# A change to a kernel

A Trainium2 kernel in raw Bass. Each change is traced through the code before it is run; then its result is given, and at the end why.

## The inputs

From the reference program:

~~~python
D_MODEL = 1024
BATCH = 1
SEQ = 512
DEPTH = 1
DEC_BATCH = 8
DEC_SEQ = 1
PAST_LEN = 2048
PAGE_SIZE = 128
DA_HEADS = D_MODEL // 256
DA_QK = 64
DA_V = 2 * DA_QK
DA_QCOLS = DA_HEADS * 2 * DA_QK
DA_COLS = 2 * DA_QCOLS + DA_HEADS * DA_V
DA_SCALE = DA_QK ** -0.5
RW_DIM = D_MODEL // 2
RW_HEAD = 64
RW_HEADS = RW_DIM // RW_HEAD
RW_W_LORA = 64
RW_A_LORA = 64
RW_G_LORA = 128
RW_PROJ = 3 * RW_DIM + RW_W_LORA + RW_A_LORA + RW_G_LORA
RW_GN_EPS = 64e-5
IN_COLS = DA_COLS + RW_PROJ
MIX_WIDTH = DA_HEADS * DA_V + RW_DIM
D_FF = ((8 * D_MODEL // 3 + 127) // 128) * 128
ROPE_THETA = 10000.0
QBLOCK = 128
ALPHA = (2 * DEPTH) ** 0.25
BETA = (8 * DEPTH) ** -0.25
LN_EPS = 1e-5
NEG = -1e30
kernel_name = 'hymba_diffattn_rwkv7_macaron_deepnorm_step'
~~~

The reference program's inputs, by name, type and shape:

~~~text
x_prompt: float32 [1, 512, 1024]
x_sample: float32 [8, 1, 1024]
cache_k: float32 [1, 160, 128, 4, 128]
cache_v: float32 [1, 160, 128, 4, 128]
state_wkv: float32 [1, 8, 8, 64, 64]
state_shift: float32 [1, 8, 1, 1792]
page_table: int32 [8, 16]
ffa_w_gu: float32 [1, 1024, 5632]
ffa_w_down: float32 [1, 2816, 1024]
ffb_w_gu: float32 [1, 1024, 5632]
ffb_w_down: float32 [1, 2816, 1024]
ln1_g: float32 [1, 1024]
ln1_b: float32 [1, 1024]
ln2_g: float32 [1, 1024]
ln2_b: float32 [1, 1024]
ln3_g: float32 [1, 1024]
ln3_b: float32 [1, 1024]
w_in: float32 [1, 1024, 3328]
w_out: float32 [1, 1024, 1024]
da_lq1: float32 [1, 64]
da_lk1: float32 [1, 64]
da_lq2: float32 [1, 64]
da_lk2: float32 [1, 64]
da_subln_g: float32 [1, 128]
rw_mu: float32 [1, 1792]
rw_w0: float32 [1, 512]
rw_w2: float32 [1, 64, 512]
rw_a0: float32 [1, 512]
rw_a2: float32 [1, 64, 512]
rw_g2: float32 [1, 128, 512]
rw_k_k: float32 [1, 512]
rw_k_a: float32 [1, 512]
rw_r_k: float32 [1, 8, 64]
rw_lnx_g: float32 [1, 512]
rw_lnx_b: float32 [1, 512]
~~~

## The kernel

This version passes the check below. Parts that the changes do not touch are left out, as marked.

~~~python
import math
import numpy as np
import concourse.bass as bass
from concourse import mybir
from contextlib import ExitStack
P = 128
D_MODEL, SEQ, DEC = 1024, 512, 8
TOK = SEQ + DEC
HALF = TOK // 2
DC = D_MODEL // P
D_FF = 2816
FC = D_FF // P
# ... lines 13 to 25 left out
CH = 64
# ... lines 27 to 32 left out
C_STRICT, C_INCL, C_LOW1, C_UNIT = (P * 4 + CH * n for n in range(4))
# ... lines 34 to 36 left out
L_CAUSAL, L_ROWS, L_PICK, L_SIGN = 0, P, P + 64, P + 96
NLATE = L_SIGN + 2
# ... lines 39 to 47 left out
    def __init__(self, body, times, before=None, ring=(1, 3, 2, 0), ring0=None):
# ... lines 49 to 56 left out
        self.used0 = [a + b for a, b in zip(before.used0, before.all_used)] if before else [0] * 4
# ... lines 58 to 80 left out
        self.used0 = [a + b for a, b in zip(before.used0, before.all_used)]
# ... lines 82 to 92 left out
PAIR_BODY = [(0, DC, (0, 1), True, True), (0, DC, (2, 3), True, True)]
# ... lines 94 to 98 left out
def layer(nc, x_in, gu_a, down_a, w_in, w_out, gu_b, down_b, consts, vecs, lams, lora, g2,
# ... lines 100 to 103 left out
    LATE_RING = (2, 3, 0, 1)
    def feed_forward(u, up, pair0):
        sevens, downs, before = [], [], up
        for n, at, body in zip(GROUPS, GROUP_AT, DOWN_BODY):
# ... lines 108 to 117 left out
    outp = Product(PAIR_BODY[::-1], 2, inp_tail, LATE_RING)
    up_b = Product(PAIR_BODY, PLAIN[1] // 2, outp, LATE_RING)
    sevens_b, downs_b = feed_forward(1, up_b, FC - PLAIN[0])
    STAGES = (up_a, *(x for two in zip(sevens_a, downs_a) for x in two), inp_head, inp, inp_tail, outp, up_b,
              *(x for two in zip(sevens_b, downs_b) for x in two))
    hi_dram = nc.dram_tensor("trunk_hi", (P, DC, TOK), f32, kind="Internal").ap()
    lo_dram = nc.dram_tensor("trunk_lo", (P, DC, TOK), f32, kind="Internal").ap()
    gates_dram = nc.dram_tensor("early_gates", (4, P, TOK), f32, kind="Internal").ap()
    ctx = ExitStack()
    with ctx:
        def sb(name, shape, dt=f32, to=ctx):
            return to.enter_context(nc.sbuf_tensor(name, shape, dt))
# ... lines 130 to 134 left out
        XH = sb("x_hi", [P, DC, TOK], f32r, trunk)
        XL = sb("x_lo", [P, DC, TOK], f32r, trunk)
        RAW = [sb(f"weights_raw{n}", [P, DC, 2 * P], f32, trunk) for n in range(2)]
        OPEN_HI, OPEN_LO = (sb(n, [P, 8, 4 * P], f32r, trunk) for n in ("weights_hi", "weights_lo"))
        WH, WL = ([x[:, 2 * n:2 * n + 2, :].rearrange("p a (k n) -> p (a k) n", n=P) for n in range(4)] for x in (OPEN_HI, OPEN_LO))
        SUMS = [sb("summed_weights0", [P, 4, 4 * P], f32, trunk)]
        trunk.close()
        mixing = ExitStack()
# ... lines 143 to 149 stand in the diff
        LATE = sb("late_constants", [P, NLATE], f32, mixing)
        MASKS = LATE[:, L_CAUSAL:L_CAUSAL + P].bitcast(mybir.dt.bfloat16)
        CW, WO, SM8 = (sb(n, [P, w], f32, mixing) for n, w in (("weight_columns", 64), ("own_weights", 64), ("own_values", 32)))
        AT = sb("weights_turned", [P, 4, SEQ], f32, mixing)
        PR = [[sb(f"map{m}{u}", [P, SEQ], f32, mixing)[:, :] for m in range(2)] for u in range(2)]
        TT, MT, RKT, PT, TKK, TV = (
            [sb(f"{n}{u}", [P, 2, 256], f32, mixing)[:, :, :] for u in range(2)]
            for n in ("t_turned", "m_turned", "rk_turned", "inverse_turned", "tokens_k", "tokens_v"))
# ... lines 158 to 164 stand in the diff
        MEAN = sb("mean_weights", [P, P])
        EPS = sb("epsilons", [P, 6])
        COS, SIN = Y[:, 0, :], Y[:, 1, :]
        ffn = ExitStack()
        HH = sb("hidden_hi", [P, max(GROUPS), TOK], f32r, ffn)
        HL = sb("hidden_lo", [P, max(GROUPS), TOK], f32r, ffn)
# ... lines 171 to 177 left out
        for to, tile in ((WH, MORE_HI), (WL, MORE_LO)):
# ... lines 179 to 181 left out
        MIXED = sb("mixed_parts", [P, IN_CHUNKS, TOK], f32r, mixed)
        sb("mixed_gap", [P, NCONST + RING_GROUPS * GROUP * 512 + 4 * P], f32, mixed)
        MIXED_EARLY = sb("mixed_early", [P, 4, TOK], f32r, mixed)
        mixed.close()
        PROJ = sb("projected", [P, IN_CHUNKS, TOK])
        CONST = sb("constants", [P, NCONST])
# ... lines 188 to 195 stand in the diff
            def __getitem__(self, at):
# ... lines 197 to 203 stand in the diff
        KEPT, KEPT_KA = sb("kept_share", [P, RC]), sb("kept_key", [P, 4])
        TABLE = sb("page_ids", [1, DEC * PAGES], i32)
        SM = sb("decode_small", [P, 16])
        QZ = sb("query_columns", [P, DA_HEADS, DEC, 32])
# ... lines 208 to 211 left out
        LAMV = FA[0]
# ... lines 213 to 222 left out
        acc_free = [sem(f"acc_free{n}") for n in range(4)]
# ... lines 224 to 255 left out
        def slab_room(act, pr, i, k):
# ... lines 257 to 262 left out
            if pr is outp and i == 0:
                act.wait_ge(slab_used, outp.slab0)
# ... lines 265 to 281 left out
        def multiply_slab(pe, pr, i, k, hi, lo, ready=None, order=None, inside=None, part=None):
# ... lines 283 to 285 left out
            if begins:
                wait_from_one(pe, acc_free[s], pr.set_uses(i, k))
# ... lines 288 to 302 left out
        def multiply_woven(pe, slabs, seq, hi, lo, ready, begun=None):
            order, seen = begun or ([], {})
            for n, (k, t) in enumerate(seq):
# ... lines 306 to 308 left out
                if k not in seen:
                    seen[k] = 0
                    pe.wait_ge(split_lo, pr.slab(i, b) + 1)
                    wait_from_one(pe, acc_free[s], pr.set_uses(i, b))
# ... lines 313 to 369 left out
        def x_sum_vector(dve, u, n):
# ... lines 371 to 373 left out
            if n == 0:
                ins = nc.vector.tensor_tensor(out, x_part(0, 0), x_part(0, 1), ALU.subtract)
            elif n == 1:
                dve.wait_ge(g("x_steps"), x_step(u, "sum", 0))
                ins = nc.vector.scalar_tensor_tensor(out=out, in0=XS[:, 0, :, :], scalar=-1.0, in1=x_part(4, 1),
                                                     op0=ALU.mult, op1=ALU.subtract)
            elif n == 2:
                ins = nc.vector.tensor_tensor(out, x_part(4, 1), x_part(0, 1), ALU.subtract)
            else:
                dve.wait_ge(g("x_steps"), x_step(u, "sum", 1))
                ins = nc.vector.scalar_tensor_tensor(out=out, in0=XS[:, 1, :, :], scalar=-1.0, in1=x_part(4, 0),
# ... lines 385 to 393 left out
        def plain_silu_scalar(act, up, i, k):
            act.wait_ge(slab_used, up.slab(i, k) + 1)
            if i:
                act.wait_ge(acc_free[2 + k], up.set_uses(i - 1, k + 2) + 1)
            nc.scalar.activation(halves(SCR[:, k, :]), accv(k), ACT.Silu).then_inc(acc_free[k], 1)
        def plain_high_scalar(act, up, i, c):
            act.wait_ge(acc_free[2 + c], up.set_uses(i, c + 2) + 1)
            nc.scalar.activation(HH[:, 2 * i + c, :], SCR[:, 2 + c, :], ACT.Copy).then_inc(h_hi, 1)
        def plain_hidden_vector(dve, up, i, c):
            dve.wait_ge(acc_free[c], up.set_uses(i, c) + 1)
            dve.wait_ge(slab_used, up.slab(i, c + 2) + 1)
            nc.vector.tensor_tensor(halves(SCR[:, 2 + c, :]), halves(SCR[:, c, :]), accv(2 + c), ALU.mult).then_inc(acc_free[2 + c], 1)
# ... lines 406 to 458 left out
        def sevens_tensor(pe, u, sv, begins):
            for j in range(sv.pairs):
                for which in sv.ORDER:
# ... lines 462 to 464 left out
                    if j == 0:
                        s = BANK_OF[which] // 2
                        pe.wait_ge(acc_free[s], sv.used0[s])
# ... lines 468 to 572 left out
        def down_added_vector(dve, down, i, k, begins):
# ... lines 574 to 576 left out
            if begins:
                nc.vector.scalar_tensor_tensor(out=halves(Y[:, c, :]), in0=halves(Y[:, c, :]), scalar=2 * ALPHA, in1=accv(s),
                                               op0=ALU.mult, op1=ALU.add).then_inc(acc_free[s], 1)
            else:
                nc.vector.tensor_tensor(halves(Y[:, c, :]), accv(s), halves(Y[:, c, :]), ALU.add).then_inc(acc_free[s], 1)
# ... lines 582 to 713 left out
        def centred(eng, n, c):
            if c < 4:
                eng.wait_ge(g("early_centred"), 4 * n + c + 1)
            else:
                eng.wait_ge(acc_free[last_set(n, c)], NORMED[n].set_uses(1, last_slab(n, c)) + 1)
# ... lines 719 to 746 left out
        def was_summed(eng, n, c):
            pr = NORMED[n]
            eng.wait_ge(acc_free[pr.body[c // 2][2][c % 2]], pr.set_uses(0, c) + 1)
# ... lines 750 to 762 left out
        def late_centre_vector(dve, n, c):
# ... lines 764 to 766 left out
            nc.vector.tensor_tensor(halves(Y[:, c, :]), accv(s), halves(Y[:, c, :]), ALU.add).then_inc(acc_free[s], 1)
        def last_centred(eng, n, h):
            if h:
                eng.wait_ge(acc_free[last_set(n, DC - 1)], NORMED[n].set_uses(1, last_slab(n, DC - 1)) + 1)
            else:
                eng.wait_ge(g("last_half_centred"), n + 1)
        def last_centre_vector(dve, n, h):
# ... lines 774 to 776 left out
            if h:
                dve.wait_ge(slab_used, NORMED[n].slab(1, last_slab(n, DC - 1)) + 1)
                nc.vector.tensor_tensor(out, acc[s][:, h, 0:HALF], out, ALU.add).then_inc(acc_free[s], 1)
# ... lines 780 to 820 left out
        def last_slab_tensor(pe, pr, n, hi, lo):
# ... lines 822 to 825 left out
            if begins:
                wait_from_one(pe, acc_free[s], pr.set_uses(1, k))
# ... lines 828 to 872 left out
        def out_vector(dve, pr, n, coef, following=None):
            for k in range(pr.slabs):
# ... lines 875 to 877 left out
                nc.vector.tensor_tensor(halves(Y[:, k, :]), accv(s), halves(Y[:, k, :]), ALU.add).then_inc(acc_free[s], 1)
# ... lines 879 to 1044 left out
        def multiply_halved(pe, pr, n):
# ... lines 1046 to 1048 left out
            def matmul(k, c, h, m):
                w, x = ((WH, XH), (WL, XH), (WH, XL))[m]
                s = pr.body[k // 2][2][k % 2]
                return nc.tensor.matmul(acc[s][:, h, 0:HALF], w[pr.slot(0, k)][:, c, :], x[:, c, HALF * h:HALF * h + HALF],
                                        start=c == 0 and m == 0, stop=c == DC - 1 and m == 2)
            def high(k, c, h):
                if c == 0:
                    s = pr.body[k // 2][2][k % 2]
                    pe.wait_ge(split_lo, pr.slab(0, k) + 1)
                    wait_from_one(pe, acc_free[s], pr.set_uses(0, k))
# ... lines 1059 to 1119 left out
        def projected(eng):
            for s in range(2):
                eng.wait_ge(acc_free[s], outp.used0[s])
# ... lines 1123 to 1135 left out
            pr, i, k = slab_of(j)
            return pr.set_uses(i, k) + 1
        def projected_chunk(eng, c):
            j = CHUNK.index(c)
            eng.wait_ge(acc_free[slab_set(j)], slab_drains(j))
# ... lines 1141 to 1149 stand in the diff
                jobs.append((name, reader, banks))
            def add_opening(*names):
                for name in names:
                    add(name, *(("s",) if name[0].startswith("tok") else ("v", 2)))
            for two, before, nxt in (((0, 1), (), (2, 3)), ((2, 3), (0, 1), ())):
# ... lines 1155 to 1165 stand in the diff
                    add(("bonus", i), "v", 2)
                if before:
                    add(("sums", before[0]), "s")
                for l in range(N_LEVELS):
# ... lines 1170 to 1231 left out
        reads, at, holds = {"v": 0, "s": 0}, 0, [None] * 4
# ... lines 1233 to 1243 left out
        def was_taken(eng, name):
            eng.wait_ge(g("bank_read_" + READER[name]), READS[name])
        def full(eng, name):
            eng.wait_ge(g("bank_full"), JOB_AT[name] + 1)
        def ring_free(pe, name):
            assert JOBS[begun["pe"]][0] == name, (name, JOBS[begun["pe"]])
            begun["pe"] += 1
            for last in sorted(BEFORE[name], key=JOB_AT.get):
                was_taken(pe, last)
        def ring_full(mm):
            mm.then_inc(g("bank_full"), 1)
        def take(eng, name):
            begun[READER[name]] += 1
            assert begun[READER[name]] == READS[name], name
            full(eng, name)
        def was_read(ins, name):
            ins.then_inc(g("bank_read_" + READER[name]), 1)
        def one(name):
            return bank(FIRST_BANK[name])
        def two_banks(name):
            return acc[FIRST_BANK[name] // 2]
        def wide(name):
            return two_banks(name)[:, :, 0:HALF]
        def heads(t):
            return t.rearrange("p h (j n) -> p h j n", n=CH)
# ... lines 1269 to 1272 left out
        def masked(c):
            return const(c, CH).unsqueeze(1).unsqueeze(1).broadcast_to([P, 2, 4, CH])
# ... lines 1275 to 1296 left out
        def half_lora_tensor(i, h):
            for part in range(2):
                rows = slice(64 * part, 64 * part + 64)
# ... lines 1300 to 1308 left out
        def half_free(pe, j):
            if j == 12:
                pe.wait_ge(acc_free[2], inp.used0[2])
# ... lines 1312 to 1363 left out
        def decays_scalar(act, i):
# ... lines 1365 to 1367 left out
            nc.scalar.activation(STEP[:, i, 2, :], LW[:, SEQ:TOK], ACT.Exp, scale=-KAPPA)
# ... lines 1369 to 1371 left out
        def exponents_vector(dve, i):
            dve.wait_ge(g("gates"), i + 1)
            then = lambda ins: dve_then(dve, ins)
            for c in range(NCH):
                at = slice(CH * c, CH * c + CH)
# ... lines 1377 to 1385 left out
        def scan_vector(dve, i, half):
            dve.wait_ge(g("gates"), i + 1)
            for c in range(4 * half, 4 * half + 4):
                at = slice(CH * c, CH * c + CH)
# ... lines 1390 to 1401 left out
        def keys_taken_vector(dve, i):
            name = ("inv_keys", i)
            dve.wait_ge(g("step_columns"), i)
            take(dve, name)
            was_read(nc.vector.scalar_tensor_tensor(out=halves(KN), in0=halves(pj(16 + i)), scalar=pv(i, 2), in1=wide(name),
                                                    op0=ALU.mult, op1=ALU.mult), name)
        def products_pool(pool, i):
            u = i % 2
            was_taken(pool, ("inv_keys", i))
# ... lines 1411 to 1417 stand in the diff
        def keys_vector(dve, i):
            dve.wait_ge(g("keys_normed"), i + 1)
            then = lambda ins: dve_then(dve, ins)
            then(nc.vector.tensor_scalar(KN, KN, 1e-12, None, ALU.max))
# ... lines 1422 to 1425 left out
        def features_vector(dve, i):
            dve.wait_ge(g("decays"), i + 1)
            u = i % 2
            nc.vector.tensor_tensor(FA[u][:, :], KN[:, 0:SEQ], CUM[:, 0:SEQ], ALU.mult)
            nc.vector.tensor_tensor(FB[u][:, :], AG[:, 0:SEQ], LW[:, 0:SEQ], ALU.mult)
            nc.vector.tensor_tensor(FK[u][:, :], PROJ[:, 16 + i, 0:SEQ], LW[:, 0:SEQ], ALU.mult).then_inc(g("features"), 1)
        def features_pool(pool, i):
            pool.wait_ge(g("decays"), i + 1)
            was_shifted(pool, 12 + i)
            pool.tensor_tensor(FR[i][:, :], PROJ[:, 12 + i, 0:SEQ], E1[:, 0:SEQ], ALU.mult).then_inc(g("r_weighted"), 1)
            pool.wait_ge(g("features"), i + 1)
            pool.tensor_copy(STEP[:, i, 0, :], KN[:, SEQ:TOK])
            pool.tensor_copy(STEP[:, i, 1, :], AG[:, SEQ:TOK]).then_inc(g("step_columns"), 1)
# ... lines 1439 to 1462 left out
        def drain_scalar(act, j):
# ... lines 1464 to 1466 left out
            if c < 12:
                nc.scalar.activation(halves(pj(c)), accv(s), ACT.Copy, scale=SCALE if c < DA_HEADS else 1.0)\
                    .then_inc(acc_free[s], 1)
# ... lines 1470 to 1473 left out
        def shift_vector(dve, j):
# ... lines 1475 to 1480 left out
            nc.vector.scalar_tensor_tensor(out=out[:, HALF:HALF + 1], in0=raw[:, 0, HALF - 1:HALF], scalar=mu,
                                           in1=out[:, HALF:HALF + 1], op0=ALU.mult, op1=ALU.add).then_inc(acc_free[s], 1)
            nc.vector.tensor_tensor(out[:, SEQ:TOK], out[:, SEQ:TOK], SHIFT[:, c - 12, :], ALU.add).then_inc(g("shifted"), 1)
# ... lines 1484 to 1499 left out
        def input_tensor(pe):
            pe_groups = 0
            for j in range(N_IN):
# ... lines 1503 to 1516 left out
                if j >= 10:
                    if j == 10:
                        pe.wait_ge(acc_free[3], inp.used0[3])
# ... lines 1520 to 1625 left out
        def decode_query_vector(dve):
            dve.wait_ge(g("roped"), 4)
            dve.wait_ge(g("query_cleared"), 1)
            for m in range(2):
                rows = slice(64 * m, 64 * m + 64)
                for h in range(DA_HEADS):
                    nc.vector.tensor_copy(QZ[rows, h, :, :].rearrange("p b c -> p (b c)")[:, m:m + 34 * 7 + 1:34].unsqueeze(2),
                                          PROJ[rows, h, SEQ:TOK].unsqueeze(2)).then_inc(g("query_set"), 1)
# ... lines 1634 to 1652 left out
        def decode_logits_scalar(act, q):
            act.wait_ge(g("pages_used"), DEC * (q + 1))
            if q == QUARTERS - 1:
                act.wait_ge(g("features"), 4)
# ... lines 1657 to 1726 left out
        def decode_own_vector(dve):
# ... lines 1728 to 1731 left out
            for s in range(2):
                ins = nc.vector.tensor_tensor(out[:, :, :, s], new[:, :, :, s], own[:, :, :, s, s], ALU.mult)
# ... lines 1734 to 1778 left out
        def attention_logits_tensor(pe, t, a, b):
            if logits_at(t, a, b):
# ... lines 1781 to 1786 left out
                for m in range(2):
                    rows = slice(64 * m, 64 * m + 64)
# ... lines 1789 to 1842 left out
        def spread(pe, name, lhs, rhs):
            ring_free(pe, name)
            for j in range(4):
                for h, p in ((0, 0), (1, 1), (0, 1), (1, 0)):
                    rows, cols = slice(64 * h, 64 * h + 64), slice(P * j + 64 * p, P * j + 64 * p + 64)
# ... lines 1848 to 1853 stand in the diff
                for r, q in ((0, 0), (1, 1), (0, 1), (1, 0)):
                    rows, cols = slice(64 * r, 64 * r + 64), slice(P * k + 64 * q, P * k + 64 * q + 64)
                    mm = nc.tensor.matmul(two_banks(name)[64 * q:64 * q + 64, r, 64 * k:64 * k + 64], flat(lhs)[rows, cols],
                                          flat(rhs)[rows, cols], start=True, stop=True)
            ring_full(mm)
        def crossed_both(pe, name, lhs, both):
            ring_free(pe, name)
            for k in range(4):
                for r, q in ((0, 0), (1, 1), (0, 1), (1, 0)):
                    rows, cols = slice(64 * r, 64 * r + 64), slice(P * k + 64 * q, P * k + 64 * q + 64)
                    mm = nc.tensor.matmul(side_by_side(name)[64 * q:64 * q + 64, r, :, 64 * k:64 * k + 64], flat(lhs)[rows, cols],
                                          both[rows, :, cols], start=True, stop=True)
            ring_full(mm)
        def gather_both(pe, name, lhs, both):
            ring_free(pe, name)
            for j in range(4):
                for p, h in ((0, 0), (1, 1), (0, 1), (1, 0)):
                    rows, cols = slice(64 * p, 64 * p + 64), slice(64 * j, 64 * j + 64)
                    mm = nc.tensor.matmul(side_by_side(name)[64 * h:64 * h + 64, p, :, cols], lhs[rows, h, cols],
                                          both[rows, :, 256 * h + 64 * j:256 * h + 64 * j + 64], start=True, stop=True)
            ring_full(mm)
        def side_by_side(name):
            return two_banks(name)[:, :, :].rearrange("p q (t m) -> p q t m", t=2)
        def crossing(name, t=0):
            return side_by_side(name)[:, :, t, :].rearrange("p q (k n) -> p q k n", n=CH)
        def gather(pe, name, *terms):
            ring_free(pe, name)
            for j in range(4):
                cols = slice(64 * j, 64 * j + 64)
                for n, (lhs, rhs) in enumerate(terms):
                    for p, h in ((0, 0), (1, 1), (0, 1), (1, 0)):
                        rows = slice(64 * p, 64 * p + 64)
                        mm = nc.tensor.matmul(two_banks(name)[64 * h:64 * h + 64, p, cols], lhs[rows, h, cols], rhs[rows, h, cols],
                                              start=n == 0, stop=n == len(terms) - 1)
            ring_full(mm)
        def turned(pe, name, src):
            ring_free(pe, name)
            for j in range(4):
                mm = nc.tensor.transpose(one(name)[:, P * j:P * j + P], src[:, P * j:P * j + P], const(C_ID))
            ring_full(mm)
        def turned_crossed(pe, name, src):
            ring_free(pe, name)
# ... lines 1896 to 1913 left out
        decode = Groups()
        LEVEL_GROUPS = ((0, 0, 0, 0, 0, 0, 0, 0, 0, 0), (0, 1, 1, 1, 1, 1, 1, 1, 1, 1))
        def ring_sum(pe, name, weights, x):
            ring_free(pe, name)
            ring_full(summed_tensor(two_banks(name), weights, x))
        def centered_tensor(pe, i):
            was_taken(pe, ("late", i))
            was_taken(pe, ("out", i))
# ... lines 1922 to 1926 left out
        def sums_tensor(pe, two):
            for i in two:
                was_taken(pe, ("centered", i))
            ring_free(pe, ("sums", two[0]))
            ring_full(folded_tensor(one(("sums", two[0])), GS))
        def inverse_tensor(pe, i):
            pe.wait_ge(g("group_inverse"), i // 2 + 1)
            ring_free(pe, ("inv", i))
            ring_full(unfolded_tensor(two_banks(("inv", i)), i % 2, GROUP_STAT))
        def keys_inverse_tensor(pe, i):
            pe.wait_ge(g("keys_inverse"), 1)
            ring_free(pe, ("inv_keys", i))
            ring_full(unfolded_tensor(two_banks(("inv_keys", i)), i - 2, KEYS_INVERSE))
# ... lines 1940 to 1943 left out
        def step_tensor(pe, i, part):
# ... lines 1945 to 1948 left out
            ring_free(pe, name)
            ring_full(nc.tensor.matmul(one(name), const(C_HEAD), VB if part == 1 else PD, start=True, stop=True))
        def opened_tensor(pe, name):
            kind, i = name
            u = i % 2
# ... lines 1954 to 1981 stand in the diff
            decode(pe)
            for i in before:
                bonus_tensor(pe, i)
            decode(pe)
            sums_tensor(pe, before)
        def levels_tensor(pe, two, before, nxt):
            a, b = two
            for l in range(N_LEVELS):
                for i in two:
# ... lines 1991 to 1997 stand in the diff
                    turned(pe, ("PT", l, i), flat(PP[i % 2]))
                if before and l in (1, 2):
                    gate_tensor(pe, before[l - 1])
                if before and l in (0, 1):
                    inverse_tensor(pe, before[l])
                for n, i in enumerate(two):
                    u = i % 2
                    attention_logits_tensor(pe, 2 * l + n, a, b)
                    decode(pe)
                    if nxt and l == 2 and n == 0:
                        keys_inverse_tensor(pe, nxt[0])
                    was_taken(pe, ("Y", l, i))
                    was_taken(pe, ("PT", l, i))
                    crossed(pe, ("Z", l, i), PT[u], YY[u])
                    attention_turn_tensor(pe, 2 * l + n, a, b)
                    decode(pe, LEVEL_GROUPS[a // 2][2 * l + n])
                if l == 1:
                    step_tensor(pe, a, 0)
                    step_tensor(pe, a, 1)
                if l == 3:
                    step_tensor(pe, a, 2)
# ... lines 2019 to 2025 stand in the diff
                was_taken(pe, ("Z", N_LEVELS - 1, i))
                turned(pe, ("PT", N_LEVELS, i), flat(PP[i % 2]))
            step_tensor(pe, b, 0)
            step_tensor(pe, b, 1)
            attention_turn_tensor(pe, 10, a, b)
            decode(pe)
            if nxt:
                keys_inverse_tensor(pe, nxt[1])
            for i in two:
                was_taken(pe, ("PT", N_LEVELS, i))
                was_taken(pe, ("tokA", i))
                was_taken(pe, ("UV", i))
                crossed_both(pe, ("W+U", i), PT[i % 2], YA[i % 2])
            attention_turn_tensor(pe, 11, a, b)
            decode(pe)
# ... lines 2041 to 2047 stand in the diff
                u = i % 2
                was_taken(pe, ("W+U", i))
                gather(pe, ("D", i), (TB[u], MT[u]), (TKK[u], TV[u]))
            decode(pe)
            if not nxt:
                rms_tensor(pe)
            for i in two:
                u = i % 2
                gather(pe, ("out", i), (MT[u], RBT[u]), (TV[u], RKT[u]))
        def chain_tensor(pe, two, nxt):
            a, b = two
            for n in range(1, NCH):
                for i in two:
                    u = i % 2
                    name = ("S", n, i)
                    was_taken(pe, ("S", n - 1, i) if n > 1 else ("D", i))
                    ring_free(pe, name)
                    for h in range(2):
                        rows = slice(64 * h, 64 * h + 64)
                        mm = nc.tensor.matmul(one(name)[rows, 0:CH], flat(PP[u])[rows, CH * n:CH * n + CH], state(i, n)[rows, :],
                                              start=True, stop=True)
                    ring_full(mm)
                if not nxt and n < 6:
                    decode(pe)
# ... lines 2072 to 2076 left out
                if nxt:
                    for name in OPENED_AT[n]:
                        opened_tensor(pe, name)
                    if n >= 5:
                        decode_weights_tensor(pe, n - 5)
                elif n in (1, 2):
                    gate_tensor(pe, n + 1)
                elif n == 4:
                    for i in range(2):
                        rms_spread_tensor(pe, i)
                elif n in (5, 6):
                    bonus_tensor(pe, n - 3)
            if nxt:
                for name in OPENED_AT["before"]:
                    opened_tensor(pe, name)
# ... lines 2092 to 2094 left out
            for i in two:
                name = ("late", i)
                was_taken(pe, ("BW+RW", i))
                ring_free(pe, name)
                for n in range(1, NCH):
                    for h in range(2):
                        rows = slice(64 * h, 64 * h + 64)
                        mm = nc.tensor.matmul(one(name)[rows, CH * n:CH * n + CH], state(i, n)[rows, :],
                                              FR[i][rows, CH * n:CH * n + CH], start=True, stop=True)
                ring_full(mm)
# ... lines 2105 to 2115 stand in the diff
            chain_tensor(pe, (a, b), nxt)
        def last_tensor(pe):
            begun = ([], {})
            def part(seq):
                multiply_woven(pe, [(outp, 0, k) for k in range(4)], seq, MH, ML, (g("mix_ready"), 0), begun)
# ... lines 2121 to 2132 left out
            was_taken(pe, ("inv", 3))
            two_slabs(2, (4, 5, 0, 1, 2, 3))
            part(woven(4, [6, 7], 2))
        def copy_out(act, name, out, src, scale=1.0):
            take(act, name)
            was_read(nc.scalar.activation(out, src, ACT.Copy, scale=scale), name)
        def centered_scalar(act, i):
            name, u = ("centered", i), i % 2
            take(act, name)
            nc.scalar.activation(halves(OT[u][:, :]), wide(name), ACT.Copy)
            was_read(nc.scalar.activation(halves(GS[u]), wide(name), ACT.Square), name)
        def sums_scalar(act, i):
            name = ("sums", i)
            take(act, name)
            was_read(nc.scalar.activation(GROUP_STAT, one(name)[:, 0:HALF], ACT.Sqrt, bias=EPS[:, 3:4], scale=1.0 / 64), name)
        def token_scalar(act, name):
            n, i = name
            out = {"tokA": TA, "tokB": TB, "tokK": TKK, "tokV": TV}[n][i % 2]
            copy_out(act, name, heads(out), one(name).rearrange("p (j h n) -> p h j n", j=4, h=2))
        def opening_scalar(act, two, before):
            if not before:
                for i in two:
                    for n in ("tokA", "tokB", "tokK", "tokV"):
# ... lines 2156 to 2186 left out
        def solve_scalar(act, two, nxt):
# ... lines 2188 to 2195 left out
            for i in two:
                name = ("W+U", i)
                take(act, name)
                nc.scalar.activation(by_parity(flat(TT[i % 2])), crossing(name, 1), ACT.Copy).then_inc(g("w_out"), 1)
# ... lines 2200 to 2226 left out
        def phase_scalar(act, a, b, before, nxt):
            two = (a, b)
            if not before:
                projected(act)
                act.wait_ge(g("spilled"), 32)
                act.dma_start(LATE[:, :], consts[:, NCONST:NCONST + NLATE]).then_inc(g("late_in"), 16)
# ... lines 2233 to 2271 left out
        def step_begin_pool(pool, i):
# ... lines 2273 to 2279 left out
            pool.tensor_tensor(by_request(VB), UNIT, per_key(PROJ[:, 20 + i, SEQ:TOK]), ALU.mult).then_inc(g("step_terms"), 1)
            pool.wait_ge(g("step_terms"), 2 * i + 1)
            pool.tensor_tensor(by_request(s), by_request(s), per_key(STEP[:, i, 2, :]), ALU.mult).then_inc(g("step_decayed"), 1)
        def step_end_pool(pool, i):
# ... lines 2284 to 2287 left out
            was_taken(pool, ("step1", i))
# ... lines 2289 to 2291 left out
            pool.tensor_tensor(by_request(PD), by_request(s), per_key(PROJ[:, 12 + i, SEQ:TOK]), ALU.mult).then_inc(g("step_read"), 1)
        def phase_pool(pool, a, b, nxt):
            two = (a, b)
            if not a:
                projected(pool)
# ... lines 2297 to 2312 left out
        def step_taken_vector(dve, i, part):
            name = (f"step{part}", i)
            take(dve, name)
            out = VB if part else PD
            x = PROJ[:, 16 + i, SEQ:TOK] if part else STEP[:, i, 1, :]
            was_read(nc.vector.tensor_tensor(by_request(out), by_request(one(name)), per_key(x), ALU.mult), name)
        def step_out_vector(dve, i):
            name = ("step2", i)
            take(dve, name)
            ins = nc.vector.tensor_tensor(by_request(VB), by_request(one(name)), UNIT, ALU.mult)
            was_read(ins, name)
            was_taken(dve, name)
            if i >= 2:
                was_taken(dve, ("gate", i - 2))
            nc.vector.reduce_sum(OT[i % 2][:, SEQ:TOK], by_request(VB), AX.X).then_inc(g("sample_out"), 1)
        def bonus_terms_vector(dve, i):
            dve.wait_ge(g("r_weighted"), i + 1)
# ... lines 2330 to 2338 stand in the diff
            was_read(nc.vector.tensor_tensor(halves(pj(20 + i)), wide(name), halves(pj(20 + i)), ALU.mult), name)
        def group_inverse_vector(dve, i):
            was_taken(dve, ("sums", i))
            nc.vector.reciprocal(GROUP_STAT, GROUP_STAT).then_inc(g("group_inverse"), 1)
        def finish_vector(dve, i):
            u = i % 2
            take(dve, ("inv", i))
            was_read(nc.vector.scalar_tensor_tensor(out=halves(OT[u][:, :]), in0=halves(OT[u][:, :]), scalar=pv(i, 5),
                                                    in1=wide(("inv", i)), op0=ALU.mult, op1=ALU.mult), ("inv", i))
            was_taken(dve, ("inv", i))
            was_taken(dve, ("bonus", i))
            nc.vector.scalar_tensor_tensor(out=OT[u][:, :], in0=OT[u][:, :], scalar=pv(i, 6), in1=pj(20 + i), op0=ALU.add,
                                           op1=ALU.add).then_inc(g("group_scaled"), 1)
        def gate_vector(dve, i):
            u, name = i % 2, ("gate", i)
            dve.wait_ge(g("group_scaled"), i + 1)
            if i >= 2:
                was_taken(dve, name)
                nc.vector.tensor_tensor(Y[:, 4 + i, :], OT[u][:, :], SCR[:, i - 2, :], ALU.mult).then_inc(g("late_gated"), 1)
                return
            take(dve, name)
# ... lines 2360 to 2378 stand in the diff
            group_inverse_vector(dve, before[0])
        def levels_vector(dve, two, before, nxt):
            a, b = two
            for l in range(N_LEVELS):
                for i in two:
                    name = ("Y", l, i)
                    take(dve, name)
                    was_read(nc.vector.tensor_tensor(by_parity(flat(YY[i % 2])), crossing(name), level_mask(l), ALU.mult), name)
# ... lines 2387 to 2390 left out
                for n, i in enumerate(two):
# ... lines 2392 to 2395 left out
                    name, p = ("Z", l, i), by_parity(flat(PP[i % 2]))
                    take(dve, name)
                    was_read(nc.vector.tensor_tensor(p, p, crossing(name), ALU.subtract), name)
# ... lines 2399 to 2539 left out
        def request_squares_scalar(act):
            name = ("request_squares", 0)
            act.wait_ge(g("d_out"), 1)
            nc.scalar.activation(by_head(SM8[:, :]), Y[:, 0:4, SEQ:TOK], ACT.Square).then_inc(g("d_squared"), 1)
# ... lines 2544 to 2566 left out
        def mixed_low(dve, n, out, src, high, done=1):
            dve.wait_ge(g("mix_hi"), n)
            ins = nc.vector.tensor_tensor(out, src, high.bitcast(f32), ALU.subtract)
# ... lines 2570 to 2775 left out
def constants():
# ... lines 2777 to 2781 left out
    rows = (s // 32 == h % 4) & (s % 32 // 2 == b) & (h // 4 == b % 2) & (s % 32 < 16)
# ... lines 2783 to 2802 left out
def kernel(**a):
# ... lines 2804 to 2819 left out
    cols = [fm(a[n], DC) for n in ("ln1_g", "ln1_b", "ln2_g", "ln2_b", "ln3_g", "ln3_b")]
# ... lines 2821 to 2854 left out
~~~

## The check

Each version is built for the chip and then run in the instruction-level simulator with its race detector on. The run must end, and the outputs must be finite and agree with the reference within bounds. A version can fail by a data race, a semaphore race, a deadlock, NaN or inf, wrong values, a read of memory that it has not written, or a refusal by the build. The simulator fills memory that was never written with NaN and refuses most reads of bytes that still belong to an earlier tile.

## Change 1, to the kernel above

~~~diff
--- before.py
+++ after.py
@@ -143,7 +143,6 @@
         PP = [sb(f"inverse{u}", [P, 2, 256], f32, mixing)[:, :, :] for u in range(2)]
         DG = [sb(f"state_added{u}", [P, SEQ], f32, mixing)[:, :] for u in range(2)]
         ST = [sb(f"decode_state{u}", [P, SEQ], f32, mixing) for u in range(2)]
-        FR2 = [sb(f"r_features{i}", [P, SEQ], f32, mixing)[:, :] for i in (2, 3)]
         PD, VB = (sb(n, [P, SEQ], f32, mixing)[:, :] for n in ("state_products", "value_blocks"))
         VT = sb("values_turned", [P, SEQ], f32, mixing)[:, :]
         OT = [sb(f"group_out{u}", [P, TOK], f32, mixing)[:, :] for u in range(2)]
@@ -158,7 +157,7 @@
         YA, BR = ([sb(f"{n}{u}", [P, 2, SEQ], f32, mixing) for u in range(2)] for n in ("level_y_tokens_a", "tokens_b_rb_turned"))
         YY, TA, TB, RBT = ([x[u][:, n, :].rearrange("p (h m) -> p h m", h=2) for u in range(2)] for x in (YA, BR) for n in range(2))
         mixing.close()
-        region = sb("first_region", [P, 4 * max((22 + 2 + 7 + 4 + 2 + 2) * SEQ + 2 * TOK + NLATE + 160, 2 * DC * TOK + 12 * DC * P + 16 * P)], mybir.dt.uint8)
+        region = sb("first_region", [P, 4 * max((22 + 7 + 4 + 2 + 2) * SEQ + 2 * TOK + NLATE + 160, 2 * DC * TOK + 12 * DC * P + 16 * P)], mybir.dt.uint8)
         Y = sb("y_sum", [P, DC, TOK])
         SCR = sb("scratch", [P, 6, TOK])
         VEC = sb("feature_vectors", [P, NVEC])
@@ -188,8 +187,11 @@
         PG = [sb(f"cache_pages{n}", [P, GROUP, 512]) for n in range(RING_GROUPS)]
         LORA = sb("lora_weights", [P, 4, P])
         LG2 = LORA
-        FEATURES = sb("features", [P, 6, SEQ])
-        FA, FB, FK = ([FEATURES[:, 2 * n + u, :] for u in range(2)] for n in range(3))
+        FEATURES = sb("features", [P, 4 * TOK])
+        FB, FK = ([FEATURES[:, SEQ * (2 * n + u):SEQ * (2 * n + u + 1)] for u in range(2)] for n in range(2))
+        RARAR = sb("receptances_and_keys", [P, 6, SEQ])
+        FA, FR = ([RARAR[:, n, :] for n in at] for at in ((2, 3), (0, 1, 4, 5)))
+        FAR = [RARAR[:, i:i + 3:2, :] for i in range(4)]
         class Chunks:
             def __init__(self, chunks):
                 self.chunks = chunks
@@ -197,7 +199,6 @@
                 return self.chunks[at[1]][at[0], at[2]]
         MH = Chunks([MIXED[:, c, :] for c in range(8, 12)] + [MIXED_EARLY[:, 0, :], MIXED_EARLY[:, 1, :], MIXED[:, 0, :], MIXED[:, 1, :]])
         ML = Chunks([MIXED[:, c, :] for c in (2, 3, 6, 7)] + [MIXED_EARLY[:, 2, :], MIXED_EARLY[:, 3, :], MIXED[:, 4, :], MIXED[:, 5, :]])
-        FR = [sb(f"r_features{i}", [P, SEQ])[:, :] for i in range(2)] + FR2
         FACTOR = Y[:, 7, :]
         LAM = sb("lambda", [P, 8])
         SHIFT, SHROWS = sb("shift_rows", [P, RC, DEC]), sb("last_rows", [P, RC, DEC + 1])
@@ -1141,9 +1142,8 @@
         def was_shifted(eng, c):
             eng.wait_ge(g("shifted"), SHIFTED.index(c) + 1)
         OPENED_AT = {1: (("tokB", 2), ("tokK", 2)), 2: (("tokV", 2), ("tokA", 2)), 3: (("tokB", 3), ("tokK", 3)),
-                     4: (("tokV", 3), ("tokA", 3)), 5: (("TT", 2),), 6: (("TT", 3),), 7: (("MT", 2),),
-                     "before": (("T", 2), ("MT", 3)),
-                     "behind": (("T", 3), ("RBT", 2), ("RKT", 2), ("RBT", 3), ("RKT", 3))}
+                     4: (("tokV", 3), ("tokA", 3)), 5: (("T+R", 2),), 6: (("T+R", 3),), 7: (("M+R", 2),),
+                     "before": (("T", 2), ("T", 3)), "behind": (("M+R", 3),)}
         def ring_order():
             jobs = []
             def add(name, reader, banks=1):
@@ -1155,11 +1155,11 @@
                 a, b = two
                 if not before:
                     for i in two:
-                        add_opening(("TT", i), ("T", i))
+                        add_opening(("T", i), ("T+R", i))
                     for i in two:
                         add_opening(*((n, i) for n in ("tokA", "tokB", "tokK", "tokV")))
                     for i in two:
-                        add_opening(*((n, i) for n in ("MT", "RBT", "RKT")))
+                        add_opening(("M+R", i))
                 for i in before:
                     add(("centered", i), "s", 2)
                 for i in before:
@@ -1411,7 +1411,7 @@
             pool.tensor_tensor(AG, KN, AG, ALU.mult)
             pool_then(pool, pool.tensor_tensor(pj(16 + i), FACTOR[:, :], pj(16 + i), ALU.mult))
             pool.wait_ge(g("decays"), i + 1)
-            full(pool, ("RKT", 1))
+            full(pool, ("M+R", 1))
             pool.tensor_tensor(FA[u][:, :], KN[:, 0:SEQ], CUM[:, 0:SEQ], ALU.mult)
             pool.tensor_tensor(FB[u][:, :], AG[:, 0:SEQ], LW[:, 0:SEQ], ALU.mult)
             pool.tensor_tensor(FK[u][:, :], PROJ[:, 16 + i, 0:SEQ], LW[:, 0:SEQ], ALU.mult).then_inc(g("features"), 1)
@@ -1848,6 +1848,14 @@
                     mm = nc.tensor.matmul(two_banks(name)[64 * p:64 * p + 64, h, 64 * j:64 * j + 64], lhs[rows, cols], rhs[rows, cols],
                                           start=True, stop=True)
             ring_full(mm)
+        def spread_both(pe, name, lhs, both):
+            ring_free(pe, name)
+            for j in range(4):
+                for h, p in ((0, 0), (1, 1), (0, 1), (1, 0)):
+                    rows, cols = slice(64 * h, 64 * h + 64), slice(P * j + 64 * p, P * j + 64 * p + 64)
+                    mm = nc.tensor.matmul(side_by_side(name)[64 * p:64 * p + 64, h, :, 64 * j:64 * j + 64], lhs[rows, cols],
+                                          both[rows, :, cols], start=True, stop=True)
+            ring_full(mm)
         def crossed(pe, name, lhs, rhs):
             ring_free(pe, name)
             for k in range(4):
@@ -1954,28 +1962,31 @@
             pe.wait_ge(g("features"), 4 if name == ("tokA", 2) else i + 1)
             if kind == "tokV":
                 was_shifted(pe, 20 + i)
-            if kind in ("RBT", "RKT"):
+            if kind in ("T+R", "M+R"):
                 pe.wait_ge(g("r_weighted"), i + 1)
             if kind == "tokA":
                 turned_crossed(pe, name, FA[u])
             elif kind in ("tokB", "tokK", "tokV"):
                 turned(pe, name, {"tokB": FB[u], "tokK": FK[u], "tokV": pj(20 + i)[:, 0:SEQ]}[kind])
+            elif kind == "T":
+                spread(pe, name, FA[u], FB[u])
             else:
-                lhs, rhs = {"TT": (FB[u], FA[u]), "T": (FA[u], FB[u]), "MT": (FK[u], FA[u]),
-                            "RBT": (FB[u], FR[i]), "RKT": (FK[u], FR[i])}[kind]
-                spread(pe, name, lhs, rhs)
+                spread_both(pe, name, {"T+R": FB, "M+R": FK}[kind][u], FAR[i])
         def opening_tensor(pe, two, before):
             if not before:
-                for i in two:
-                    for n in ("TT", "T"):
+                pe.wait_ge(acc_free[0], outp.used0[0])
+                opened_tensor(pe, ("T", two[0]))
+                pe.wait_ge(acc_free[1], outp.used0[1])
+                opened_tensor(pe, ("T+R", two[0]))
+                for i in two[1:]:
+                    for n in ("T", "T+R"):
                         opened_tensor(pe, (n, i))
                 for i in two:
                     for n in ("tokA", "tokB", "tokK", "tokV"):
                         opened_tensor(pe, (n, i))
                     decode(pe)
                 for i in two:
-                    for n in ("MT", "RBT", "RKT"):
-                        opened_tensor(pe, (n, i))
+                    opened_tensor(pe, ("M+R", i))
                 return
             for i in before:
                 centered_tensor(pe, i)
@@ -1991,7 +2002,7 @@
                     if l:
                         was_taken(pe, ("Z", l - 1, i))
                     else:
-                        was_taken(pe, ("TT", i))
+                        was_taken(pe, ("T+R", i))
                         pe.wait_ge(g("inverse_begun"), i + 1)
                     crossed(pe, ("Y", l, i), TT[i % 2], PP[i % 2])
                 for i in two:
@@ -2019,7 +2030,7 @@
         def solve_tensor(pe, two, nxt):
             a, b = two
             for i in two:
-                was_taken(pe, ("MT", i))
+                was_taken(pe, ("M+R", i))
                 was_taken(pe, ("tokV", i))
                 crossed(pe, ("UV", i), MT[i % 2], TV[i % 2])
             for i in two:
@@ -2041,7 +2052,6 @@
             for i in two:
                 u = i % 2
                 pe.wait_ge(g("w_out"), i + 1)
-                was_taken(pe, ("RKT", i))
                 gather_both(pe, ("BW+RW", i), TT[u], BR[u])
             decode(pe)
             for i in two:
@@ -2105,11 +2115,8 @@
             if nxt:
                 for name in OPENED_AT["behind"]:
                     opened_tensor(pe, name)
-                    if name[0] == "RKT":
-                        decode(pe)
+                    decode(pe, 2)
         def phase_tensor(pe, a, b, before, nxt):
-            if not before:
-                projected(pe)
             opening_tensor(pe, (a, b), before)
             levels_tensor(pe, (a, b), before, nxt)
             solve_tensor(pe, (a, b), nxt)
@@ -2330,9 +2337,8 @@
             dve.wait_ge(g("step_read"), i + 1)
             nc.vector.scalar_tensor_tensor(out=pj(12 + i), in0=pj(12 + i), scalar=pv(i, 4), in1=pj(16 + i), op0=ALU.mult,
                                            op1=ALU.mult).then_inc(g("bonus_terms"), 1)
-        def masked_out(dve, name, out, mask):
-            take(dve, name)
-            was_read(nc.vector.tensor_tensor(heads(out), heads(two_banks(name)[:, :, 0:256]), masked(mask), ALU.mult), name)
+        def masked_out(out, name, side, mask):
+            return nc.vector.tensor_tensor(heads(out), heads(side_by_side(name)[:, :, side, :]), masked(mask), ALU.mult)
         def bonus_vector(dve, i):
             name = ("bonus", i)
             take(dve, name)
@@ -2360,19 +2366,25 @@
             was_read(nc.vector.tensor_tensor(halves(Y[:, 4 + i, :]), halves(OT[u][:, :]), wide(name), ALU.mult), name)
         def opened_vector(dve, name):
             n, i = name
-            out, mask = {"TT": (TT, C_STRICT), "T": (PP, C_LOW1), "MT": (MT, C_STRICT), "RBT": (RBT, C_INCL), "RKT": (RKT, C_INCL)}[n]
-            masked_out(dve, name, out[i % 2], mask)
+            u, keys = i % 2, int(i < 2)
+            take(dve, name)
+            if n == "T+R":
+                masked_out(TT[u], name, keys, C_STRICT)
+                was_read(masked_out(RBT[u], name, 1 - keys, C_INCL), name)
+            if n == "M+R":
+                masked_out(MT[u], name, keys, C_STRICT)
+                was_read(masked_out(RKT[u], name, 1 - keys, C_INCL), name)
             if n == "T":
+                was_read(masked_out(PP[u], name, 0, C_LOW1), name)
                 was_taken(dve, name)
                 nc.vector.tensor_tensor(heads(PP[i % 2]), masked(C_UNIT), heads(PP[i % 2]), ALU.subtract).then_inc(g("inverse_begun"), 1)
         def opening_vector(dve, two, before):
             if not before:
                 for i in two:
-                    for n in ("TT", "T"):
+                    for n in ("T", "T+R"):
                         opened_vector(dve, (n, i))
                 for i in two:
-                    for n in ("MT", "RBT", "RKT"):
-                        opened_vector(dve, (n, i))
+                    opened_vector(dve, ("M+R", i))
                 return
             for i in before:
                 bonus_vector(dve, i)
~~~

### Trace

1. Hunks in order.
- `FR2` (two [P,512] tiles) leaves the `mixing` stack, so every later mixing tile moves down 1024 floats. The first arm of `region` drops `2 * SEQ`.
- `FEATURES` goes from 6*512 to 4*520 floats and holds FB and FK. The new `RARAR` [P,6,512] holds FA in slots 2,3 and FR in slots 0,1,4,5, with pair views `FAR`. The old FR tiles go.
- `OPENED_AT` and `ring_order` merge TT/RBT into `T+R` and MT/RKT into `M+R`. `T` comes first, and T(3) moves to "before".
- The pool's `full` target becomes `("M+R", 1)`.
- `spread_both` is new. `opened_tensor` and `opening_tensor` change, and the two waits of `projected(pe)` are placed inside the latter.
- Waits on TT, MT and RKT are renamed or removed. The "behind" decodes become `decode(pe, 2)`.
- `masked_out` and `opened_vector` select a side of the paired result.

2. Do the `FAR` slices pair the right tiles? `RARAR[:, i:i + 3:2, :]` gives slots (0,2) = FR0, FA0 for i=0; (1,3) = FR1, FA1 for i=1; (2,4) = FA0, FR2 for i=2; and (3,5) = FA1, FR3 for i=3. The keys sit on side 1, 1, 0, 0. `keys = int(i < 2)` gives 1, 1, 0, 0, and `1 - keys` picks the receptances. All four agree.

3. Products: the old pairs were TT=(FB,FA), RBT=(FB,FR), MT=(FK,FA), RKT=(FK,FR). The new stationary operand is FB for `T+R` and FK for `M+R`, against `FAR[i]`. Masks remain STRICT for TT and MT, INCL for RBT and RKT, LOW1 for PP. The values are the same.

4. `spread_both` geometry. The output is `side_by_side(name)[64p:64p+64, h, :, 64j:64j+64]`, 64 partitions by 2 by 64 columns at offsets 64j and 256+64j of bank h. The last trip, j=3, ends at column 512, within 2 KiB. The moving operand `both[rows, :, cols]` is 64 x 2 x 64 with a slot step of 1024 elements, inside the partition. Could two row tiles meet in one bank and quadrant, which the Trainium skill's PSUM page says raises a collision? Rows 64h always write bank h, so row tile 0 stays in the first bank and row tile 1 in the second. Each matmul has `start=True, stop=True`, and a cleared bit harms nothing because nothing accumulates here.

5. Vector reads. `side_by_side(name)[:, :, side, :]` is [P,2,256], and `heads` makes [P,2,4,64], the shape of `masked`. There is one PSUM input and one SBUF mask. For `T`, `spread` writes columns 0 to 255 of each bank, which is side 0. Only the second masked read of a pair carries `was_read`. VectorE's queue is strict FIFO, and the first read has the same engine ahead of it, so the increment stands for both, as FK's increment stands for FA and FB in `features_vector`.

6. Ring order. Phase 0 adds T(0), T+R(0), T(1), T+R(1), then eight token jobs, then M+R(0), M+R(1). `opening_tensor` issues two[0]'s pair, the loop over `two[1:]`, tokens, then M+R: the same list. `opening_vector` takes T, T+R, T, T+R, M+R, M+R, matching the "v" reader. The second phase's order comes from the shared `OPENED_AT`; its expansions in `ring_order` and `chain_vector` are left out. The assert in `ring_free` checks PE order.

7. Is a bank overwritten before its input-product drain? `projected` waited for acc_free[0] and acc_free[1] at `outp.used0`. T(0) now waits on set 0. The ring has four banks starting at 0, and T and T+R take two each, so T(0) takes banks 0,1 and T+R(0) takes banks 2,3 behind `pe.wait_ge(acc_free[1], outp.used0[1])`. T(1) wraps to 0,1 behind `ring_free`. Both values are unchanged. T(0)'s matmuls may now run before set 1 has drained, but that drain touches banks 2,3 and PROJ, not banks 0,1, and the input matmuls complete before T.

8. Removed waits. Levels read TT after `("T+R", i)`. Solve reads MT after `("M+R", i)`. `gather_both` BW+RW needs RBT, covered by the `T+R` wait in levels, and TB behind the retained chain. The "out" gather reads RKT, whose write carries the M+R increment awaited at the start of solve. Removing `was_taken(pe, ("RKT", i))` leaves no bare read.

9. Early rewriting. T+R(2) at n=5 writes TT[0] and RBT[0]. The last phase 0 readers of these, BW+RW and "out", are earlier on PE, and PE matmuls complete in program order, so `full` covers them. M+R(2) at n=7 rewrites MT[0] and RKT[0], also past "out". T(3) in "before" rewrites PP[1]; the last PP reader is S(7,1), issued earlier. The late matmuls read `state(i, n)` and FR[i]. Where `state` lives is left out.

10. Feature overwrites. The pool rewrites FA, FB and FK for i=2 after `full(pool, ("M+R", 1))`. PE issues that job after T, T+R and the tokens, so all phase 0 reads are done. FR[2] and FR[3] have slots 4 and 5 to themselves; FR[0] and FR[1], still read by "late", keep slots 0 and 1. `T+R` and `M+R` both wait for `r_weighted` at i+1.

11. `MIXED_EARLY` follows PROJ's extent and a gap equal to CONST, PG and LORA, so it is FEATURES' 2080 floats exactly. It now covers FK1, where formerly it reached 32 floats into FK0. The last FK1 reader is M+R(3) in "behind". The gated results it receives for i=0,1 need `take(dve, ("gate", i))`, and PE issues gate in the later levels. This ordering holds for i=0,1; the write itself is left out. RARAR lies above that tile.

12. Mixing layout. Old sum: 5120 + 512 + 1040 + 226 + 160 + 2048 + 2048 + 6144 + 4096 = 21394 floats; new: 20370, matching the formula. The second arm is 8320 + 12288 + 2048 = 22656, so region does not shrink. RAW spans 8320 to 12416: RAW[0] now meets PR and TT0 where it met AT's tail and PR, and RAW[1] now reaches MT1 and part of RKT0. Could an output-weight load land while these are live? The guards for those loads are in left-out lines, so no fault is established.

13. Space: FEATURES -992, old FR tiles -1024, RARAR +3072, region 0, giving +1056 floats or 4224 bytes per partition. NCONST, the page ring and other widths are left out, so the total cannot be formed.

14. `decode(pe, 2)` runs once, for M+R(3), in place of two `decode(pe)` after RKT(2) and RKT(3). `LEVEL_GROUPS` passes 0 or 1 in the same position, which fits a count, so two groups stay two. The body of `Groups` is left out.

15. Weighing: no printed line yields a fault. What remains is the shifted overlap of mixing tiles with weight buffers and 4224 more bytes, both resting on unseen lines. The riskiest new access is the paired read of `FAR[i]` with its side choice, closed by `keys = int(i < 2)` and the `r_weighted` wait. The forecast is that the version passes.

Verdict before the run: it passes the check (chance of passing: 79 in 100).

### Result

The version passed the check. It also gave the right result on a Trainium2 chip.

## Why change 1 passed

A near version failed with a data race:

~~~text
RaceCondition: Single-core race (core 0)
WRITE(mixed_early) without proper synchronization with prior op WRITE(receptances_and_keys) that updates pages_in4 to 368, but this WRITE only waited on pages_in4 >= 320. The prior op is SDMA packets on HWDGE queue of SP (qSPDynamicHW) engines 0,1,2,3,4,5,6,7,8,9,10,11,12,13,14,15 (#307 on engine 0).
[cut]
~~~

From that version to this one:

~~~diff
--- before.py
+++ after.py
@@ -188,6 +188,6 @@
         LORA = sb("lora_weights", [P, 4, P])
         LG2 = LORA
-        FEATURES = sb("features", [P, 4, SEQ])
-        FB, FK = ([FEATURES[:, 2 * n + u, :] for u in range(2)] for n in range(2))
+        FEATURES = sb("features", [P, 4 * TOK])
+        FB, FK = ([FEATURES[:, SEQ * (2 * n + u):SEQ * (2 * n + u + 1)] for u in range(2)] for n in range(2))
         RARAR = sb("receptances_and_keys", [P, 6, SEQ])
         FA, FR = ([RARAR[:, n, :] for n in at] for at in ((2, 3), (0, 1, 4, 5)))
~~~

The tile `MIXED_EARLY` overlays later storage by address. `mixed_gap` spans `NCONST + RING_GROUPS * GROUP * 512 + 4 * P`, which matches CONST, the page tiles and `LORA`, so `mixed_early` begins where `FEATURES` begins. It needs 4 x 520 = 2080 floats. The line `FEATURES = sb("features", [P, 4 * TOK])` reserves exactly that, and `RARAR` starts beyond it. FB and FK use only the first 2048 floats.

The near version reserved `[P, 4, SEQ]`, 2048 floats. The last 32 floats of `mixed_early`, 128 bytes per partition, then fell on the start of `receptances_and_keys`, inside slot 0, which holds `FR[0]`. The message names exactly these two tiles: a write of `mixed_early` had waited only for `pages_in4 >= 320`, while an SP DMA write into `receptances_and_keys` raises it to 368. That a page load reuses this storage follows from the message; its code is left out.

The deciding rule comes from the code and the message: an overlay may write only bytes whose earlier accesses are ordered before its writes. Before the change `FEATURES` had 3072 floats, so the same 2080 ended inside it, 32 floats into FK0. The paired layout shrank it, and `4 * TOK` keeps the full extent. The value paths also hold: `keys = int(i < 2)` matches the slot order of `FAR`.

The trace in hindsight. The forecast was right. Step 11 decided it: it counted `mixed_early` as 2080 floats, equal to the new `FEATURES`, and placed `RARAR` above it. Step 11 did not foresee page DMAs into `RARAR`, which only the message shows. The pass settles for the simulator the doubts left in steps 6, 12, 13 and 14, and in step 9 on where `state` lives: job order, the RAW overlap, the 4224 added bytes per partition and `decode(pe, 2)`. The chip run gave the right result too. Steps 6, 9, 11, 12, 13 and 14 rested partly on left-out lines; step 7's bank numbers for T and T+R were inferred, since the bank allocation is not printed.

To carry over. When a tile is split or shrunk and another tile overlays its address range, recount the overlay's end in elements against the new tile, since a width of `SEQ` and one of `TOK` differ by 8 columns per row and the excess lands on the next tile.
